# Unit-slot load counting, the first mixer's Tensor-engine work order, and the wait for the small constants

A Trainium2 kernel in raw Bass, reviewed for correctness before it was run.

## The reference

~~~python
import math
import jax
import jax.numpy as jnp
from jax import lax
import numpy as np
D_MODEL = 1024
BATCH = 1
SEQ = 256
DEPTH = 2
HEAD_DIM = 64
N_HEADS = D_MODEL // HEAD_DIM
A_HEADS = N_HEADS // 2
B_HEADS = N_HEADS - A_HEADS
B_KV_HEADS = max(1, B_HEADS // 4)
C_HEADS = N_HEADS
C_KV_HEADS = max(1, C_HEADS // 4)
MIX_WIDTH = N_HEADS * HEAD_DIM
A_PATTERNS = ((128, 1), (512, 4), (2048, 16))
A_BLOCK = 64
B_WINDOW = 128
B_BLOCK = 128
C_BLOCK = 128
GRID_W = 64
ROPE_THETA = 10000.0
ROPE_AXIS_DIM = HEAD_DIM // 2
ALIBI_MAX_BIAS = 8.0
RMS_EPS = 1e-6
MOE_GROUPS = 4
MOE_EXPERTS = 8
MOE_TOP_K = 2
MOE_D_FF = D_MODEL // 4
A_W = A_HEADS * HEAD_DIM
B_QW = B_HEADS * HEAD_DIM
B_KVW = B_KV_HEADS * HEAD_DIM
AB_SPLITS = (A_W, 2 * A_W, 3 * A_W, 3 * A_W + B_QW, 3 * A_W + B_QW + B_KVW)
AB_PROJ = 3 * A_W + B_QW + 2 * B_KVW
C_QW = C_HEADS * HEAD_DIM
C_KVW = C_KV_HEADS * HEAD_DIM
C_SPLITS = (C_QW, C_QW + C_KVW)
C_PROJ = C_QW + 2 * C_KVW
N_EVEN = (DEPTH + 1) // 2
N_ODD = DEPTH // 2
kernel_name = 'hybrid_dilated_window_axial_hmoe'
def _rmsnorm(x, g):
    x32 = x.astype(jnp.float32)
    y = x32 * lax.rsqrt(jnp.mean(x32 * x32, axis=-1, keepdims=True) + RMS_EPS)
    return (y * g.astype(jnp.float32)).astype(x.dtype)
def _alibi_slopes(n):
    return jnp.asarray(2.0 ** (-ALIBI_MAX_BIAS * np.arange(1, n + 1) / n), dtype=jnp.float32)
def _banded_attention(q, k, v, half_window, block, dist_scale, slopes, sink=None):
    b, L, H, hd = q.shape
    hkv = k.shape[2]
    grp = H // hkv
    nblk = -(-L // block)
    lp = nblk * block
    kw = block + 2 * half_window
    qp = jnp.pad(q, ((0, 0), (0, lp - L), (0, 0), (0, 0)))
    pad_k = ((0, 0), (half_window, lp - L + half_window), (0, 0), (0, 0))
    kp = jnp.pad(k, pad_k)
    vp = jnp.pad(v, pad_k)
    key_idx = np.arange(nblk)[:, None] * block + np.arange(kw)[None, :]
    kb = kp[:, key_idx]
    vb = vp[:, key_idx]
    qb = qp.reshape(b, nblk, block, hkv, grp, hd)
    s = jnp.einsum('bnqkgd,bnskd->bnkgqs', qb, kb, preferred_element_type=jnp.float32) * (hd ** -0.5)
    qpos = np.arange(nblk)[:, None] * block + np.arange(block)[None, :]
    kpos = key_idx - half_window
    rel = np.abs(kpos[:, None, :] - qpos[:, :, None])
    valid = (rel <= half_window) & (kpos[:, None, :] >= 0) & (kpos[:, None, :] < L)
    dist = jnp.asarray(rel, dtype=jnp.float32) * dist_scale
    slopes_kg = slopes.reshape(hkv, grp)
    s = s - slopes_kg[None, None, :, :, None, None] * dist[None, :, None, None, :, :]
    s = jnp.where(valid[None, :, None, None], s, -jnp.inf)
    m = jnp.max(s, axis=-1, keepdims=True)
    if sink is not None:
        sink_b = sink.astype(jnp.float32).reshape(hkv, grp)[None, None, :, :, None, None]
        m = jnp.maximum(m, sink_b)
    p = jnp.exp(s - m)
    l = jnp.sum(p, axis=-1, keepdims=True)
    if sink is not None:
        l = l + jnp.exp(sink_b - m)
    o = jnp.einsum('bnkgqs,bnskd->bnqkgd', p.astype(v.dtype), vb, preferred_element_type=jnp.float32)
    o = o / jnp.moveaxis(l[..., 0], -1, 2)[..., None]
    lse = jnp.moveaxis((m + jnp.log(l))[..., 0], -1, 2)
    o = o.reshape(b, lp, H, hd)[:, :L]
    lse = lse.reshape(b, lp, H)[:, :L]
    return o, lse
def _to_strided(t, dil):
    b, S, h, hd = t.shape
    return t.reshape(b, S // dil, dil, h, hd).transpose(0, 2, 1, 3, 4).reshape(b * dil, S // dil, h, hd)
def _from_strided(t, b, dil):
    bd, L = t.shape[0], t.shape[1]
    rest = t.shape[2:]
    t = t.reshape((b, dil, L) + rest)
    t = jnp.moveaxis(t, 1, 2)
    return t.reshape((b, L * dil) + rest)
def _dilated_mixture(q, k, v, slopes):
    b = q.shape[0]
    outs, lses = [], []
    for window, dil in A_PATTERNS:
        half = (window // 2) // dil
        o, lse = _banded_attention(_to_strided(q, dil), _to_strided(k, dil), _to_strided(v, dil),
                                   half, A_BLOCK, float(dil), slopes)
        outs.append(_from_strided(o, b, dil))
        lses.append(_from_strided(lse, b, dil))
    w = jax.nn.softmax(jnp.stack(lses, axis=0), axis=0)
    return jnp.sum(w[..., None] * jnp.stack(outs, axis=0), axis=0)
def _mixer_ab(h, w_in, a_qn, a_kn, b_qn, b_kn, b_sink, w_out):
    b, S, _ = h.shape
    proj = jnp.einsum('bsd,de->bse', h, w_in)
    qa, ka, va, qb, kb, vb = jnp.split(proj, AB_SPLITS, axis=-1)
    qa = _rmsnorm(qa.reshape(b, S, A_HEADS, HEAD_DIM), a_qn)
    ka = _rmsnorm(ka.reshape(b, S, A_HEADS, HEAD_DIM), a_kn)
    va = va.reshape(b, S, A_HEADS, HEAD_DIM)
    qb = _rmsnorm(qb.reshape(b, S, B_HEADS, HEAD_DIM), b_qn)
    kb = _rmsnorm(kb.reshape(b, S, B_KV_HEADS, HEAD_DIM), b_kn)
    vb = vb.reshape(b, S, B_KV_HEADS, HEAD_DIM)
    slopes = _alibi_slopes(A_HEADS + B_HEADS)
    oa = _dilated_mixture(qa, ka, va, slopes[0::2])
    ob, _ = _banded_attention(qb, kb, vb, B_WINDOW, B_BLOCK, 1.0, slopes[1::2], sink=b_sink)
    o = jnp.concatenate([oa.reshape(b, S, A_W), ob.reshape(b, S, B_QW)], axis=-1).astype(h.dtype)
    return jnp.einsum('bse,ed->bsd', o, w_out)
def _axial_rope_tables(seq_len):
    rows = seq_len // GRID_W
    row = jnp.broadcast_to(jnp.arange(rows, dtype=jnp.float32)[:, None], (rows, GRID_W)).reshape(-1)
    col = jnp.broadcast_to(jnp.arange(GRID_W, dtype=jnp.float32)[None, :], (rows, GRID_W)).reshape(-1)
    inv_freq = ROPE_THETA ** (-jnp.arange(0, ROPE_AXIS_DIM, 2, dtype=jnp.float32) / ROPE_AXIS_DIM)
    ang_r = row[:, None] * inv_freq[None, :]
    ang_c = col[:, None] * inv_freq[None, :]
    return jnp.cos(ang_r), jnp.sin(ang_r), jnp.cos(ang_c), jnp.sin(ang_c)
def _rotate(t, cos, sin):
    half = t.shape[-1] // 2
    t1, t2 = t[..., :half], t[..., half:]
    c = cos[None, :, None, :]
    s = sin[None, :, None, :]
    return jnp.concatenate([t1 * c - t2 * s, t2 * c + t1 * s], axis=-1)
def _apply_axial_rope(x, cr, sr, cc, sc):
    x32 = x.astype(jnp.float32)
    out = jnp.concatenate([_rotate(x32[..., :ROPE_AXIS_DIM], cr, sr),
                           _rotate(x32[..., ROPE_AXIS_DIM:], cc, sc)], axis=-1)
    return out.astype(x.dtype)
def _dense_blocked_attention(q, k, v):
    b, S, H, hd = q.shape
    hkv = k.shape[2]
    grp = H // hkv
    nq = S // C_BLOCK
    qb = q.reshape(b, nq, C_BLOCK, hkv, grp, hd).transpose(1, 0, 2, 3, 4, 5)
    def one_block(qblk):
        s = jnp.einsum('bqkgd,bskd->bkgqs', qblk, k, preferred_element_type=jnp.float32) * (hd ** -0.5)
        p = jax.nn.softmax(s, axis=-1)
        o = jnp.einsum('bkgqs,bskd->bqkgd', p.astype(v.dtype), v, preferred_element_type=jnp.float32)
        return o.astype(q.dtype)
    o = lax.map(one_block, qb)
    return o.transpose(1, 0, 2, 3, 4, 5).reshape(b, S, H, hd)
def _mixer_c(h, w_in, qn, kn, w_out):
    b, S, _ = h.shape
    proj = jnp.einsum('bsd,de->bse', h, w_in)
    q, k, v = jnp.split(proj, C_SPLITS, axis=-1)
    q = _rmsnorm(q.reshape(b, S, C_HEADS, HEAD_DIM), qn)
    k = _rmsnorm(k.reshape(b, S, C_KV_HEADS, HEAD_DIM), kn)
    v = v.reshape(b, S, C_KV_HEADS, HEAD_DIM)
    cr, sr, cc, sc = _axial_rope_tables(S)
    q = _apply_axial_rope(q, cr, sr, cc, sc)
    k = _apply_axial_rope(k, cr, sr, cc, sc)
    o = _dense_blocked_attention(q, k, v).reshape(b, S, C_QW)
    return jnp.einsum('bse,ed->bsd', o, w_out)
def _hier_moe(h, wg, bg, we, be, w_gate, w_up, w_down):
    b, S, d = h.shape
    xt = h.reshape(b * S, d)
    pg = jax.nn.softmax(jnp.einsum('nd,dg->ng', xt, wg, preferred_element_type=jnp.float32)
                        + bg.astype(jnp.float32), axis=-1)
    g_idx = jnp.argmax(pg, axis=-1)
    onehot_g = jax.nn.one_hot(g_idx, MOE_GROUPS, dtype=jnp.float32)
    p_grp = jnp.sum(pg * onehot_g, axis=-1)
    logits_e = jnp.einsum('nd,gde->nge', xt, we, preferred_element_type=jnp.float32) + be.astype(jnp.float32)[None]
    sel = jnp.einsum('nge,ng->ne', logits_e, onehot_g)
    pe = jax.nn.softmax(sel, axis=-1)
    top_p, top_i = lax.top_k(pe, MOE_TOP_K)
    top_p = top_p / jnp.sum(top_p, axis=-1, keepdims=True)
    w_e = jnp.sum(top_p[..., None] * jax.nn.one_hot(top_i, MOE_EXPERTS, dtype=jnp.float32), axis=1)
    comb = p_grp[:, None, None] * onehot_g[:, :, None] * w_e[:, None, :]
    y = jnp.zeros((b * S, d), jnp.float32)
    for g in range(MOE_GROUPS):
        a = jnp.einsum('nd,edf->nef', xt, w_gate[g], preferred_element_type=jnp.float32)
        u = jnp.einsum('nd,edf->nef', xt, w_up[g], preferred_element_type=jnp.float32)
        act = jax.nn.silu(a) * u * comb[:, g, :, None]
        y = y + jnp.einsum('nef,efd->nd', act.astype(xt.dtype), w_down[g], preferred_element_type=jnp.float32)
    return y.reshape(b, S, d).astype(h.dtype)
def setup_inputs(seed: int = 0) -> dict:
    key = jax.random.key(seed)
    ks = jax.random.split(key, 21)
    def nrm(k, shape, scale):
        return jax.random.normal(k, shape, jnp.float32) * scale
    def gain(k, shape):
        return 1.0 + 0.02 * jax.random.normal(k, shape, jnp.float32)
    return {
        'x': nrm(ks[0], (BATCH, SEQ, D_MODEL), 1.0),
        'mix_norm': gain(ks[1], (DEPTH, D_MODEL)),
        'ffn_norm': gain(ks[2], (DEPTH, D_MODEL)),
        'ab_w_in': nrm(ks[3], (N_EVEN, D_MODEL, AB_PROJ), D_MODEL ** -0.5),
        'a_q_norm': gain(ks[4], (N_EVEN, HEAD_DIM)),
        'a_k_norm': gain(ks[5], (N_EVEN, HEAD_DIM)),
        'b_q_norm': gain(ks[6], (N_EVEN, HEAD_DIM)),
        'b_k_norm': gain(ks[7], (N_EVEN, HEAD_DIM)),
        'b_sink': nrm(ks[8], (N_EVEN, B_HEADS), 0.5),
        'ab_w_out': nrm(ks[9], (N_EVEN, MIX_WIDTH, D_MODEL), MIX_WIDTH ** -0.5),
        'c_w_in': nrm(ks[10], (N_ODD, D_MODEL, C_PROJ), D_MODEL ** -0.5),
        'c_q_norm': gain(ks[11], (N_ODD, HEAD_DIM)),
        'c_k_norm': gain(ks[12], (N_ODD, HEAD_DIM)),
        'c_w_out': nrm(ks[13], (N_ODD, C_QW, D_MODEL), C_QW ** -0.5),
        'moe_group_w': nrm(ks[14], (DEPTH, D_MODEL, MOE_GROUPS), D_MODEL ** -0.5),
        'moe_group_b': nrm(ks[15], (DEPTH, MOE_GROUPS), 0.01),
        'moe_expert_w': nrm(ks[16], (DEPTH, MOE_GROUPS, D_MODEL, MOE_EXPERTS), D_MODEL ** -0.5),
        'moe_expert_b': nrm(ks[17], (DEPTH, MOE_GROUPS, MOE_EXPERTS), 0.01),
        'moe_w_gate': nrm(ks[18], (DEPTH, MOE_GROUPS, MOE_EXPERTS, D_MODEL, MOE_D_FF), D_MODEL ** -0.5),
        'moe_w_up': nrm(ks[19], (DEPTH, MOE_GROUPS, MOE_EXPERTS, D_MODEL, MOE_D_FF), D_MODEL ** -0.5),
        'moe_w_down': nrm(ks[20], (DEPTH, MOE_GROUPS, MOE_EXPERTS, MOE_D_FF, D_MODEL), MOE_D_FF ** -0.5),
    }
def reference(x, mix_norm, ffn_norm, ab_w_in, a_q_norm, a_k_norm, b_q_norm, b_k_norm, b_sink, ab_w_out,
              c_w_in, c_q_norm, c_k_norm, c_w_out, moe_group_w, moe_group_b, moe_expert_w, moe_expert_b,
              moe_w_gate, moe_w_up, moe_w_down):
    for layer in range(DEPTH):
        i = layer // 2
        h = _rmsnorm(x, mix_norm[layer])
        if layer % 2 == 0:
            x = x + _mixer_ab(h, ab_w_in[i], a_q_norm[i], a_k_norm[i], b_q_norm[i], b_k_norm[i],
                              b_sink[i], ab_w_out[i])
        else:
            x = x + _mixer_c(h, c_w_in[i], c_q_norm[i], c_k_norm[i], c_w_out[i])
        h = _rmsnorm(x, ffn_norm[layer])
        x = x + _hier_moe(h, moe_group_w[layer], moe_group_b[layer], moe_expert_w[layer], moe_expert_b[layer],
                          moe_w_gate[layer], moe_w_up[layer], moe_w_down[layer])
    return x
_drawn_inputs = setup_inputs
def setup_inputs(seed=0):
    import zlib
    import numpy as np
    out = dict(_drawn_inputs(seed))
    spreads = {}
    factors = {'a_q_norm': 4.461,
     'a_k_norm': 4.843,
     'b_q_norm': 4.103,
     'b_k_norm': 5.337,
     'c_q_norm': 6.049,
     'c_k_norm': 5.5,
     'moe_group_b': 4.681}
    for name, (base, spread) in spreads.items():
        noise = np.random.default_rng([zlib.crc32(name.encode()), seed]).standard_normal(out[name].shape)
        drawn = base * np.exp(spread * noise) if base else spread * noise
        out[name] = jnp.asarray(drawn.astype(out[name].dtype))
    for name, factor in factors.items():
        out[name] = (out[name] * factor).astype(out[name].dtype)
    return out
~~~

## The kernel before

This version failed with a data race:

~~~text
RaceCondition: Single-core race (core 0)
READ(small) without proper synchronization with prior op WRITE(small) that updates small_inputs_loaded to 16, but this READ only waited on small_inputs_loaded >= 0. The prior op is SDMA packets on HWDGE queue of SP (qSPDynamicHW) engines 0,1,2,3,4,5,6,7,8,9,10,11,12,13,14,15 (#6 on engine 0).
Prior Instruction I-74 :  SP DMACopy out=[dt.float32@small_set+32:[[1912, 128], [1, 1880]]] in=[dt.float32@in_small_set+32:[[1912, 128], [1, 1880]]] queue=qSPDynamicHW mode=Copy oob_is_err=True cce_op=AluOpType.bypass single_packet=False ant_dge_precooked=True  update:S[small_inputs_loaded]+=16
Current Instruction I-1400 :  PE Matmult wait:S[squares_added]>=1 out=[dt.float32@banks_set+2560:[[4096, 128], [1, 1]]] in=[dt.float32@small_set+288:[[1912, 128], [1, 1]], dt.float32@heads_set:[[2048, 128], [1, 128]]] start_tensor_calc=True stop_tensor_calc=True tile_size=(128, 128) tile_position=(0, 0) 
~~~

Parts that the change does not touch are left out, as marked.

~~~python
from contextlib import ExitStack
import numpy as np
import concourse.bass as bass
from concourse import mybir
ALU = mybir.AluOpType
ACT = mybir.ActivationFunctionType
F32 = mybir.dt.float32
I32 = mybir.dt.int32
AX = mybir.AxisListType.X
P = 128
D = 1024
SEQ = 256
NT = SEQ // P
NC = D // P
HD = 64
HEADS = 16
PAIRS = HEADS // 2
A_HEADS = B_HEADS = 8
GRID_W = 64
EPS = 1e-6
GROUPS, PER_GROUP = 4, 8
EXPERTS = GROUPS * PER_GROUP
DFF = 256
NR = GROUPS + EXPERTS
SLOTS = 32
ROUNDS = SEQ // SLOTS
BATCH = 4
BATCHES = EXPERTS // BATCH
HALF = 512
FAR = 1e30
UNIT = 2048
LOW, HIGH = 16, 4
STAGE = BATCH
PER_BATCH = 3 * STAGE
PER_ROUND = 3 * EXPERTS
LOOP = 4
BEFORE_EXTRA = 4
SLABS = (9, 6)
OUTS = 4
S_GAIN = 0
S_IDENT = S_GAIN + 4 * NC
S_TRI = S_IDENT + P
S_ONES = S_TRI + P
S_IOTA = S_ONES + P
S_REV4 = S_IOTA + P
S_REV32 = S_REV4 + GROUPS
S_BASE = S_REV32 + EXPERTS
S_HEADG = S_BASE + EXPERTS
S_GQ = S_HEADG + 4
S_GK = S_GQ + HD
S_SINK = S_GK + HD
S_RB = S_SINK + B_HEADS
S_RW = S_RB + 2 * NR
S_ROPE = S_RW + 2 * NC * NR
S_ALL = S_ROPE + 4 * NT * HD
T_DIST, T_MA, T_MB, T_ALL = 0, NT * SEQ, 2 * NT * SEQ, 3 * NT * SEQ
def shape_constants():
# ... lines 58 to 60 left out
    t[:, S_ONES:S_ONES + P] = 1.0
    t[:, S_IOTA:S_IOTA + P] = np.arange(P)[None]
    t[:, S_REV4:S_REV4 + GROUPS] = np.arange(GROUPS, 0, -1)[None]
    t[:, S_REV32:S_REV32 + EXPERTS] = np.arange(EXPERTS, 0, -1)[None]
    t[:, S_BASE:S_BASE + EXPERTS] = SLOTS * np.arange(EXPERTS)[None]
    tok = np.arange(NT)[None, :] * P + np.arange(P)[:, None]
    inv_freq = np.float32(10000.0) ** (-np.arange(0, 32, 2, dtype=np.float32) / np.float32(32))
    cos, sin = [], []
    for axis in ((tok // GRID_W), (tok % GRID_W)):
        ang = (axis.astype(np.float32)[..., None] * inv_freq).astype(np.float32)
        cos += [np.cos(ang), np.cos(ang)]
        sin += [-np.sin(ang), np.sin(ang)]
    rope = t[:, S_ROPE:S_ALL].reshape(P, 4, NT, HD)
    for i in range(2):
        rope[:, 2 * i] = np.concatenate(cos, -1)
        rope[:, 2 * i + 1] = np.concatenate(sin, -1)
    return t
def distance_tables():
    q = (np.arange(NT)[None, :, None] * P + np.arange(P)[:, None, None])
    k = np.arange(SEQ)[None, None, :]
    dist = np.abs(q - k)
    count = (dist <= 64).astype(int)
    for window, dil in ((512, 4), (2048, 16)):
        count = count + ((dist % dil == 0) & (dist <= window // 2))
    t = np.zeros((P, T_ALL), np.float32)
    t[:, T_DIST:T_MA] = dist.reshape(P, -1)
    t[:, T_MA:T_MB] = np.where(count > 0, -np.log(np.maximum(count, 1)), FAR).reshape(P, -1)
    t[:, T_MB:T_ALL] = np.where(dist <= 128, 0.0, FAR).reshape(P, -1)
    return t
def slope(i):
    return float(np.float32(2.0 ** (-8.0 * (i + 1) / HEADS)))
SLAB_PLAN = [
    [("heads", 0, 0, 0), ("keys", 2, 0, 1), ("values", 4, 0, None),
     ("heads", 1, 2, 0), ("keys", 3, 2, 1), ("values", 5, 256, None),
     ("heads", 6, 4, 2), ("shared2", 8, 4, 3), ("heads", 7, 6, 2)],
    [("shared4", 4, 0, "k"), ("values", 5, 0, None),
     ("heads", 0, 0, "q"), ("heads", 1, 2, "q"), ("heads", 2, 4, "q"), ("heads", 3, 6, "q")],
]
def first_unit(layer, part):
    at = 0 if layer == 0 else SLABS[0] + OUTS + PER_ROUND
    return at + {"in": 0, "out": SLABS[layer], "experts": SLABS[layer] + OUTS}[part]
UNITS = first_unit(1, "experts") + PER_ROUND
def place_units():
    free = {s: (-1, None) for s in range(LOW)}
    loads = [0] * (LOW + HIGH)
    where = []
    for layer in range(2):
        outs, experts = first_unit(layer, "out"), first_unit(layer, "experts")
        high = {s: (outs - 0.5, "heads") for s in range(LOW, LOW + HIGH)}
        for n in range(first_unit(layer, "in"), experts + PER_ROUND):
            may = dict(free)
            if experts <= n < experts + PER_ROUND - LOW:
                may.update(high)
            s = min(may, key=lambda k: (may[k][0], k))
            loads[s] += 1
            where.append((s, loads[s], may[s][1]))
            seen = experts - 0.5 if outs <= n < experts else n
            (high if s >= LOW else free)[s] = (seen, n)
    return where
WHERE = place_units()
def hybrid_moe_kernel(nc, xT_d, small_d, dist_d, ab_in, ab_out, c_in, c_out, gate_d, up_d, down_d, out_d):
    with ExitStack() as ctx:
        def sb(name, shape, dt=F32):
            return ctx.enter_context(nc.sbuf_tensor(name, shape, dt))
        def sem(name):
            return ctx.enter_context(nc.semaphore(name))
        low = [sb(f"ring{i}", [P, UNIT]) for i in range(LOW)]
        shared = sb("shared", [P, HIGH * UNIT])
        xT = sb("xT", [P, NC, SEQ])
        hT = sb("hT", [P, NC, SEQ])
        heads = sb("heads", [P, NC, SEQ])
        desk = sb("desk", [P, 2560])
        small = sb("small", [P, S_ALL])
        neg_sink = sb("neg_sink", [P, B_HEADS])
        mean = sb("mean", [P, NT])
        rstd = sb("rstd", [P, NT])
        head_eps = sb("head_eps", [P, NT])
        newton = sb("newton", [P, 2, NT * 4])
        head_ss = sb("head_ss", [P, NT * 4])
        head_rs = sb("head_rs", [P, NT * 4])
        negmax = sb("negmax", [P, 2, NT])
        rowsum = sb("rowsum", [P, 2, NT])
        rowinv = sb("rowinv", [P, 2, NT])
        sink_e = sb("sink_e", [P, 2, NT])
        logit = sb("logit", [P, NT, NR])
        r_g = sb("r_g", [P, 6, NT, GROUPS])
        r_s = sb("r_s", [P, 12, NT])
        rank = sb("rank", [P, 2, NT])
        first_slot = sb("first_slot", [P, 2, NT])
# ... lines 150 to 155 left out
        banks = ctx.enter_context(nc.psum_tensor("banks", [P, 8, HALF], F32))
        ring = low + [shared[:, i * UNIT:(i + 1) * UNIT] for i in range(HIGH)]
        def ring_of(n):
            s = WHERE[n][0]
            return low[s][:, :] if s < LOW else shared[:, (s - LOW) * UNIT:(s - LOW + 1) * UNIT]
        gains = small[:, S_GAIN:S_IDENT].rearrange("p (m c) -> p m c", c=NC)
        ident = small[:, S_IDENT:S_IDENT + P]
# ... lines 163 to 172 left out
        VW = 640
# ... lines 174 to 201 left out
        Y = [6, 7, 0, 1]
        s_gain = sem("gains_loaded")
        s_x = [sem(f"x_loaded{i}") for i in range(4)]
        s_w0 = [sem(f"first_slab_loaded{i}") for i in range(4)]
        s_small = sem("small_inputs_loaded")
        s_unit = [sem(f"unit_loaded{i}") for i in range(LOW + HIGH)]
        s_used = sem("units_used")
        s_prep = sem("pool_prepared")
# ... lines 210 to 221 left out
        s_hT_ps = sem("headT_in_psum")
        s_hT = sem("headT_ready")
        s_sc_ps = sem("scores_in_psum")
        s_sc = sem("scores_max_ready")
# ... lines 226 to 246 left out
        class Signals:
            def __init__(self, name):
                self.unit = s_unit if name == "main" else [sem(f"extra_unit{i}") for i in range(LOW)]
                self.used = s_used if name == "main" else sem("extra_units_used")
                self.slots = sem(name + "_slots_ready")
# ... lines 252 to 270 left out
        class Main:
# ... lines 272 to 280 left out
            def arrived(self, eng, step, place, stage):
                for j in range(STAGE):
                    s, turn, _ = WHERE[self.unit0 + PER_BATCH * place + STAGE * stage + j]
                    eng.wait_ge(s_unit[s], 16 * turn)
            def used(self, step, place, stage):
                return self.unit0 + PER_BATCH * place + STAGE * (stage + 1)
        class Extra:
            sig, slot = extra, slot_extra
            def __init__(self, layer, rnd):
                self.layer = layer
                self.before = (ROUNDS - 1) * layer - 1 + rnd
                self.round = self.before
                self.turns = self.before * (PER_ROUND // LOW) + 1
            def index(self, step, place):
                return self.before * BATCHES + 1 + (LOOP * step + place)
            def weights(self, place, stage, j):
                return low[(PER_BATCH * place + STAGE * stage + j) % LOW][:, :]
            def arrived(self, eng, step, place, stage):
                for j in range(STAGE):
                    k = PER_BATCH * place + STAGE * stage + j
                    eng.wait_ge(extra.unit[k % LOW],
                                16 * (k // LOW + 1) + 16 * (LOOP * PER_BATCH // LOW) * step + 16 * self.turns)
            def used(self, step, place, stage):
                return (PER_BATCH * place + STAGE * (stage + 1)) + LOOP * PER_BATCH * step + LOW * self.turns
        PER_SLOTS = 6
        def after(eng, s, count):
            if not isinstance(count, int) or count > 0:
                eng.wait_ge(s, count)
        def start_signals(eng, per_batch):
            for s, count in per_batch:
                eng.sem_inc(s, count)
        def extra_rounds(eng, layer, one_round, counts):
            eng.wait_ge(s_most, layer + 1)
            most = eng.value_load(most_i[0:1, 0:1], min_val=0, max_val=SEQ)
            with eng.If(most > SLOTS):
                eng.wait_ge(main.combined, (BATCHES - 1) * layer + BEFORE_EXTRA)
                eng.wait_ge(main.out_a, BATCHES * layer + BEFORE_EXTRA)
                eng.wait_ge(main.out_v, BATCHES * layer + BEFORE_EXTRA)
                eng.wait_ge(main.chain, 8 * (BATCHES * layer + BEFORE_EXTRA))
                with eng.Fori(1, ROUNDS) as rnd:
                    one_round(Extra(layer, rnd))
                eng.wait_ge(extra.combined, (ROUNDS - 1) * BATCHES * (layer + 1) + 1)
                eng.wait_ge(extra.used, (ROUNDS - 1) * PER_ROUND * (layer + 1) + LOW)
                eng.wait_ge(extra.chain, 8 * ((ROUNDS - 1) * BATCHES * (layer + 1) + 1))
            with eng.Else():
                for s, count in counts:
                    eng.sem_inc(s, (ROUNDS - 1) * count)
        def per_round(per_batch):
            return [(s, BATCHES * count) for s, count in per_batch]
        def all_batches(eng, layer, batch, one_round, counts):
            rd = Main(layer)
            for b in range(BATCHES):
                if b == BEFORE_EXTRA:
                    extra_rounds(eng, layer, one_round, counts)
                batch(rd, 0, b)
        def loop_batches(eng, rd, batch):
            with eng.Fori(0, BATCHES // LOOP) as step:
                for place in range(LOOP):
                    batch(rd, step, place)
        def pair_place(layer, i):
            if layer == 1:
                return i // 2, (HD * (i // 2),) * 2
            if i < A_HEADS // 2:
                return i, (2 * HD * i, 2 * HD * i + HD)
            g = (2 * i - A_HEADS) // 4
            return 4 + g, (512 + HD * g,) * 2
        QK_SLAB = [[1, 4, 7, 8], [2, 3, 4, 5]]
        V_SLAB = [[2, 5, 7, 7], [1, 1, 1, 1]]
        SLAB_BANK = [[6, 7, 6, 7, 6, 7, 6, 7, 6], [2, 3, 6, 7, 6, 7]]
        OPEN = [[0], [0, 1]]
        def order_of_mixer_0():
            parts = [("slab", s, part) for s in range(1, SLABS[0]) for part in range(4)]
            out = [("sums", 0, 0)]
            def fill(count):
                for _ in range(count):
                    what, s, part = parts.pop(0)
                    out.append((what, s, part))
                    if part == 2:
                        out.append(("turn", s - 1, 0))
            def left_over(n):
                out.extend([("turn", SLABS[0] - 1, 0)] if n == 0 else [])
            fill(8)
            out.append(("turn", 2, 0))
            out.append(("turn", 1, 0)) if ("turn", 1, 0) not in out else None
            fills = [(3, 3), (3, 3), (3, 3), (2, 2), (1, 1), (0, 0), (0, 0), (0, 0)]
            rows = {5: [(0, 0)], 6: [(0, 1), (0, 2)], 7: [(0, 3), (0, 4)]}
            for i in range(PAIRS):
                if i:
                    out.append(("turn_prob", i - 1, 0))
                out.append(("scores", i, 0))
                fill(fills[i][0])
                for g, k in rows.get(i, []):
                    out.append(("project", g, k))
                if i:
                    out.append(("prob_values", i - 1, 0))
                fill(fills[i][1])
                if i == 4:
                    left_over(0)
                if i == 5:
                    out.append(("residual", 0, 0))
            assert not parts
            return out
        def order_of_mixer_1():
            out = [("sums", 0, 0), ("rotate", 0, 0)]
            out += [("slab", 2, part) for part in range(4)]
            out += [("turn", 0, 0), ("rotate", 2, 0)]
            out += [("slab", 3, part) for part in range(4)]
            out += [("slab", 4, 0), ("slab", 4, 1), ("turn", 2, 0)]
            middle = {
                0: ([("slab", 4, 2), ("slab", 4, 3), ("rotate", 3, 0)], [("slab", 5, 0), ("slab", 5, 1)]),
                1: ([("slab", 5, 2), ("slab", 5, 3)], [("turn", 3, 0), ("rotate", 4, 0)]),
                2: ([("residual", 0, 0), ("project", 0, 0)], [("turn", 4, 0)]),
                3: ([("project", 0, 1)], [("rotate", 5, 0)]),
                4: ([("project", 0, 2)], [("turn", 5, 0)]),
                5: ([("project", 0, 3)], []),
                6: ([("project", 0, 4)], []),
                7: ([("project", 0, 5)], []),
            }
            for i in range(PAIRS):
                if i:
                    out.append(("turn_prob", i - 1, 0))
                out.append(("scores", i, 0))
                out += middle[i][0]
                if i:
                    out.append(("prob_values", i - 1, 0))
                out += middle[i][1]
            return out
        def order_of_tail(layer):
            done = 5 if layer == 0 else 6
            out = [("residual", 1, 0)] + [("project", 1, k) for k in range(3)] + [("turn_prob", PAIRS - 1, 0)]
            out += [("project", 1, k) for k in range(3, 6)] + [("prob_values", PAIRS - 1, 0)]
            out += [("project", 0, k) for k in range(done, 7)] + [("project", 1, 6)]
            out += [("project", 0, 7), ("project", 1, 7)]
            return out
        ORDER = [order_of_mixer_0() + order_of_tail(0), order_of_mixer_1() + order_of_tail(1)]
        TURNS = [[], []]
        for lay in range(2):
            for s, (kind, _, tile, g) in enumerate(SLAB_PLAN[lay]):
                if kind in ("heads", "keys", "shared2"):
                    TURNS[lay].append((s, kind, tile, g, 0))
                elif kind == "shared4":
                    TURNS[lay] += [(s, kind, tile, g, 0), (s, kind, tile + 2, g, 1)]
        def turns_before(layer, slab):
            return (len(TURNS[0]) if layer else 0) + sum(t[0] < slab for t in TURNS[layer])
# ... lines 425 to 427 left out
        NORMED = [(lay, s) for lay in range(2) for s in range(SLABS[lay]) if SLAB_PLAN[lay][s][0] != "values"]
# ... lines 429 to 442 left out
        def _(sp):
# ... lines 444 to 450 left out
            def load(n, src):
                s, turn, was = WHERE[n]
                if was == "heads":
                    sp.wait_ge(s_att, PAIRS * (1 if n < first_unit(1, "in") else 2))
                elif was is not None:
                    sp.wait_ge(s_used, was + 1)
                sp.dma_start(ring_of(n), src).then_inc(s_unit[s], 16)
            for layer in range(2):
                for s in range(layer == 0, SLABS[layer]):
                    load(first_unit(layer, "in") + s, (ab_in, c_in)[layer][s])
                    if layer == 0 and s == 1:
                        sp.dma_start(small[:, S_IDENT:S_ALL], small_d[:, S_IDENT:S_ALL]).then_inc(s_small, 16)
                        sp.dma_start(dist, dist_d[:, :]).then_inc(s_small, 16)
                for s in range(OUTS):
                    load(first_unit(layer, "out") + s, (ab_out, c_out)[layer][s])
                weights = (gate_d, up_d, down_d)
                def load_round(rd):
                    sp.wait_ge(extra.used, LOW * rd.turns)
                    for k in range(PER_ROUND):
                        if k >= LOW:
                            sp.wait_ge(extra.used, LOW * rd.turns + k - LOW + 1)
                        e = BATCH * (k // PER_BATCH) + k % STAGE
                        sp.dma_start(low[k % LOW][:, :], weights[k % PER_BATCH // STAGE][layer, e])\
                            .then_inc(extra.unit[k % LOW], 16)
                for k in range(PER_ROUND):
                    if k == PER_BATCH * BEFORE_EXTRA:
                        extra_rounds(sp, layer, load_round, [(u, 16 * PER_ROUND // LOW) for u in extra.unit])
                    e = BATCH * (k // PER_BATCH) + k % STAGE
                    load(first_unit(layer, "experts") + k, weights[k % PER_BATCH // STAGE][layer, e])
# ... lines 480 to 484 left out
        def _(pool):
# ... lines 486 to 490 left out
            pool.wait_ge(s_gain, 16)
            pool.wait_ge(s_small, 32)
            G = nc.gpsimd
            for c in (0, 2):
                link(G.tensor_scalar(head_g[:, c:c + 1], head_g[:, c:c + 1], -1.0, None, ALU.mult))
            for c in (1, 3):
                link(G.tensor_scalar(head_g[:, c:c + 1], head_g[:, c:c + 1], 8.0, None, ALU.mult))
            G.tensor_scalar(neg_sink[:, :], sink, -1.0, None, ALU.mult).then_inc(s_prep, 1)
            def table(h):
                if h >= 2:
# ... lines 501 to 503 left out
                b = bias[:, h % 2, :, :].rearrange("p t k -> p (t k)")
                link(G.tensor_scalar(b, dist[:, T_DIST:T_DIST + HALF], slope(i), None, ALU.mult))
                G.tensor_tensor(b, b, dist[:, mask:mask + HALF], ALU.add).then_inc(s_bias, 1)
            table(0)
            table(1)
            for l in range(2):
                G.tensor_tensor(router_w[:, l, :, :], router_w[:, l, :, :],
                                gains[:, 2 * l + 1, :].unsqueeze(2).to_broadcast([P, NC, NR]), ALU.mult)\
                    .then_inc(s_prep, 1)
            for i, (g, scale) in enumerate(((gq_bc, -1.0), (gk_bc, 8.0))):
                link(G.tensor_scalar(g, g, scale, None, ALU.mult))
                for t in range(NT):
                    cos = rope[:, 2 * i, t, :]
                    G.tensor_tensor(cos, cos, g, ALU.mult).then_inc(s_prep, 1)
                    for b in range(2):
                        sin = rope[:, 2 * i + 1, t, :].rearrange("p (a b j) -> p a b j", a=2, b=2)[:, :, b, :]
                        G.tensor_tensor(sin, sin, g.rearrange("p (a b j) -> p a b j", a=2, b=2)[:, :, 1 - b, :],
                                        ALU.mult).then_inc(s_prep, 1)
            for h in range(2, HEADS):
                table(h)
        PREP = 1 + 2 + 2 * NT * 3
        @block.tensor
        def _(pe):
            def slab_weights(layer, s):
                return ring_of(first_unit(layer, "in") + s).rearrange("p (c n) -> p c n", c=NC)
            def slab_arrived(layer, s):
                where, turn, _ = WHERE[first_unit(layer, "in") + s]
                pe.wait_ge(s_unit[where], 16 * turn)
            def open_slabs(layer):
                for c in range(NC):
                    if c % 2 == 0:
                        pe.wait_ge(s_h, 4 * layer + c // 2 + 1)
                        if layer == 0:
                            pe.wait_ge(s_w0[c // 2], 16)
                    for s in OPEN[layer]:
                        if layer and c == 0:
                            slab_arrived(layer, s)
                        for t in range(NT):
                            ins = pe.matmul(bank2(SLAB_BANK[layer][s], NT)[:, t, :], hT[:, c, t * P:(t + 1) * P],
                                            slab_weights(layer, s)[:, c, :], start=(c == 0 and t == 0),
                                            stop=(c == NC - 1), skip_group_check=True)
                        if c == NC - 1:
                            ins.then_inc(s_used, 1)
            def sums(layer):
                pe.wait_ge(s_presum, layer + 1)
                for t in range(NT):
                    ins = pe.matmul(bank(5)[:, t:t + 1], first_sq[:, t * P:(t + 1) * P], ones[:, 0:1],
                                    start=True, stop=True)
                ins.then_inc(s_ms_ps, 1)
            def slab(layer, s, part):
                if part == 0:
                    b = SLAB_BANK[layer][s]
                    if b in SLAB_BANK[layer][:s]:
                        slab_read(pe, layer, max(k for k in range(s) if SLAB_BANK[layer][k] == b))
                    elif layer:
                        pe.wait_ge(s_sqx, 4 * 2 * layer + 4)
                    slab_arrived(layer, s)
                w = slab_weights(layer, s)
                t = part // 2
                for c in range(NC // 2 * (part % 2), NC // 2 * (part % 2 + 1)):
                    ins = pe.matmul(bank2(SLAB_BANK[layer][s], NT)[:, t, :], hT[:, c, t * P:(t + 1) * P], w[:, c, :],
                                    start=(c == 0), stop=(c == NC - 1))
                if part == 3:
                    ins.then_inc(s_used, 1)
            def turn(layer, s):
                done = turns_before(layer, s)
                k = norm_slabs_before(layer, s) % 2
                for (ts, _, _, _, part) in TURNS[layer]:
                    if ts != s:
                        continue
                    pe.wait_ge(s_slab, norm_slabs_before(layer, s) + 1)
                    if done:
                        pe.wait_ge(s_hT, done)
                    else:
                        pe.wait_ge(s_small, 32)
                    if done == turns_before(layer, 0):
                        pe.wait_ge(s_rstd, 2 * layer + 1)
                    for c in range(2):
                        for t in range(NT):
                            src = head_rows(layer, s, k, part)[:, t, c * P:(c + 1) * P]
                            ins = pe.transpose(bank2(5, 2)[:, c, t * P:(t + 1) * P], src, ident)
                    ins.then_inc(s_hT_ps, 1)
                    done += 1
            def scores(layer, i):
                g = HEADS * layer + 2 * i
                kt, _ = pair_place(layer, i)
                if i % 2 == 0:
                    pe.wait_ge(s_hT, turns_before(layer, QK_SLAB[layer][i // 2] + 1))
                if layer == 0:
                    after(pe, s_sc, NT * g)
                elif i:
                    pe.wait_ge(s_p, g)
                else:
                    pe.wait_ge(s_sqx, 4 * 2 * layer + 4)
                for t in range(NT):
                    for r in range(2):
                        rows = slice(r * HD, (r + 1) * HD)
                        ins = pe.matmul(bank2(r, NT)[:, t, :], heads[rows, i, t * P:(t + 1) * P], keysT[rows, kt, :],
                                        start=True, stop=True)
                        if t == NT - 1:
                            ins.then_inc(s_sc_ps, 1)
            def turn_prob(layer, i):
                if layer and i == 0:
                    slab_read(pe, layer, 0)
                    slab_read(pe, layer, 1)
                for r in range(2):
                    g = HEADS * layer + 2 * i + r
                    pe.wait_ge(s_norm, g + 1)
                    if i:
                        pe.wait_ge(s_pT, g - 1)
                    for c in range(NT):
                        for t in range(NT):
                            ins = pe.transpose(bank2(2 + r, NT)[:, c, t * P:(t + 1) * P],
                                               prob[:, r, t, c * P:(c + 1) * P], ident)
                    ins.then_inc(s_pT_ps, 1)
            def prob_values(layer, i):
                pe.wait_ge(s_pT, HEADS * layer + 2 * i + 2)
                pe.wait_ge(s_val, values_before(layer, V_SLAB[layer][i // 2] + 1))
                after(pe, s_att, PAIRS * layer + i)
                _, cols = pair_place(layer, i)
                for c in range(NT):
# ... lines 625 to 627 left out
                ins.then_inc(s_pv_ps, 1)
            def residual(layer, g):
                if g == 0:
                    for s in range(SLABS[layer] - 2, SLABS[layer]):
                        slab_read(pe, layer, s)
                elif layer == 0:
# ... lines 634 to 653 left out
            def router(layer):
                TB = {(0, 0): 2, (1, 0): 3, (0, 1): 5, (1, 1): 2}
# ... lines 656 to 694 left out
            def batch(rd, step, place):
# ... lines 696 to 698 left out
                if sig is main and place == 0:
                    pe.wait_ge(s_tok, NT * (rd.layer + 1))
                after(pe, sig.out_a, g)
                after(pe, sig.out_v, g)
                for c in range(NC):
                    for t in range(NT):
# ... lines 705 to 708 left out
                pe.wait_ge(s_most, rd.layer + 1)
                after(pe, sig.scatter, g)
                after(pe, sig.hidden, g)
                for stage in range(2):
                    rd.arrived(pe, step, place, stage)
# ... lines 714 to 741 left out
                for c in range(NC):
# ... lines 743 to 746 left out
                    if last and c % 2 == 1:
                        ins.then_inc(s_y, 1)
                    elif not last and c == 0:
                        ins.then_inc(sig.used, STAGE)
                    elif not last and c == NC - 1:
                        ins.then_inc(sig.combined, 1)
                    elif last and c == 0:
# ... lines 754 to 756 left out
            start_signals(pe, extra.by_pe)
            pe.sem_inc(extra.used, LOW)
            for layer in range(2):
                open_slabs(layer)
                for what, i, part in ORDER[layer]:
                    if what == "sums":
                        sums(layer)
                    elif what == "slab":
                        slab(layer, i, part)
                    elif what == "turn":
                        turn(layer, i)
                    elif what == "scores":
                        scores(layer, i)
                    elif what == "turn_prob":
                        turn_prob(layer, i)
                    elif what == "prob_values":
                        prob_values(layer, i)
                    elif what == "residual":
                        residual(layer, i)
                    elif what == "project":
                        project(layer, i, part)
# ... lines 778 to 781 left out
        def _(act):
            A = nc.scalar
# ... lines 784 to 812 left out
            def take_heads(layer, s):
                i = turns_before(layer, s)
                for (ts, kind, tile, g, _) in TURNS[layer]:
# ... lines 816 to 821 left out
                    A.activation(dst[:, tile:tile + 2, :], bank2(5, 2), ACT.Copy,
                                 scale=1.0 if layer else head_g[:, g:g + 1]).then_inc(s_hT, 1)
                    i += 1
            def exponentials(layer, h):
# ... lines 826 to 837 left out
            def take_probT(layer, i):
                for r in range(2):
                    act.wait_ge(s_pT_ps, HEADS * layer + 2 * i + r + 1)
                    after(act, s_pv_ps, PAIRS * layer + i)
                    A.activation(probT[:, r, :, :], bank2(2 + r, NT), ACT.Copy).then_inc(s_pT, 1)
            def take_att(layer, i):
                act.wait_ge(s_pv_ps, PAIRS * layer + i + 1)
                A.activation(attT[:, i, :], bank(4)[:, 0:SEQ], ACT.Copy).then_inc(s_att, 1)
            def router(layer):
                m = 2 * layer + 1
                TB = [2, 3, 5, 2]
# ... lines 849 to 873 left out
            def batch(rd, step, place):
                sig, g = rd.sig, rd.index(step, place)
                act.wait_ge(sig.used, rd.used(step, place, 0))
                after(act, sig.hidden, g)
                A.activation(silu, bank(4)[:, 0:DFF], ACT.Silu).then_inc(sig.silu, 1)
                act.wait_ge(sig.turned, g + 1)
# ... lines 880 to 893 left out
            for layer in range(2):
# ... lines 895 to 897 left out
                for what, i, part in ORDER[layer]:
                    if what == "slab" and part == 3:
                        slab(layer, i)
                    elif what == "turn":
                        take_heads(layer, i)
                    elif what == "scores":
# ... lines 904 to 913 left out
        def _(dve):
            n = [0]
            V = nc.vector
# ... lines 917 to 920 left out
            def inverse_root(y, v, k):
                half, cube = newton[:, 0, 0:k], newton[:, 1, 0:k]
                link(V.tensor_scalar(half.bitcast(I32), v.bitcast(I32), 1, None, ALU.logical_shift_right))
                link(V.tensor_scalar(y.bitcast(I32), half.bitcast(I32), -1.0, float(0x5f3759df), ALU.mult, ALU.add))
                for _ in range(3):
# ... lines 926 to 928 left out
            def inverse_rms(m):
# ... lines 930 to 933 left out
                if m % 2 == 0:
                    link(V.tensor_scalar(head_eps[:, :], mean[:, :], HD * EPS, None, ALU.mult))
                dve.sem_inc(s_rstd, 1)
            def begin(layer):
                for cp in range(4):
                    if layer == 0:
# ... lines 940 to 942 left out
                        for c in (2 * cp, 2 * cp + 1):
                            ins = V.tensor_scalar(hT[:, c, :], xT[:, c, :], gains[:, 0, c:c + 1], None, ALU.mult)
                        ins.then_inc(s_h, 1)
                    else:
# ... lines 947 to 1046 left out
            def normalise_prob(layer, h):
# ... lines 1048 to 1052 left out
                for t in range(NT):
                    ins = V.tensor_scalar(prob[:, b, t, :], prob[:, b, t, :], rowinv[:, b, t:t + 1], None, ALU.mult)
                ins.then_inc(s_norm, 1)
            def take_residual(layer):
# ... lines 1057 to 1063 left out
            def router(layer):
                G = [r_g[:, i, :, :] for i in range(6)]
                E = [r_e[:, i, :, :] for i in range(8)]
                S = [r_s[:, i, :] for i in range(12)]
# ... lines 1068 to 1106 left out
            def router_weights(layer):
                G5 = r_g[:, 5, :, :]
                S = [r_s[:, i, :] for i in range(12)]
                dve.wait_ge(s_re, 2 * layer + 2)
                link(V.tensor_reduce(S[7], G5, AX, ALU.add))
                link(V.tensor_scalar(S[8], S[6], 1.0, None, ALU.add))
                link(V.tensor_tensor(S[9], S[8], S[7], ALU.mult))
                link(V.reciprocal(weight[:, 0, :], S[9]))
# ... lines 1115 to 1121 left out
            def begin_round(rd):
                sig, links = rd.sig, [0]
                def then(ins):
                    links[0] += 1
                    ins.then_inc(sig.slots, 1)
                    dve.wait_ge(sig.slots, PER_SLOTS * rd.round + links[0])
                after(dve, sig.chain, 8 * rd.index(0, 0))
                lo, both = flat(inside[:, 0, :, :]), flat(inside[:, 1, :, :])
                fr, fs = flat(rank[:, :, :]), flat(rd.slot[:, :, :])
                if sig is extra:
                    then(V.tensor_scalar(fr, fr, -float(SLOTS), None, ALU.add))
                    then(V.tensor_scalar(lo, fr, 0.0, None, ALU.is_ge))
                    then(V.scalar_tensor_tensor(both, fr, float(SLOTS), lo, ALU.is_lt, ALU.mult))
                    then(V.tensor_scalar(lo, both, -1.0, 1.0e6, ALU.add, ALU.mult))
# ... lines 1136 to 1141 left out
            def batch(rd, step, place):
                sig, g, slot = rd.sig, rd.index(step, place), rd.slot
                dve.wait_ge(sig.slots, PER_SLOTS * (rd.round + 1))
                after(dve, sig.chain, 8 * g)
                after(dve, sig.gather_ps, 2 * g)
                for t in range(NT):
                    V.tensor_scalar(onehot[:, 1, t, :], iota, slot[:, 0, t:t + 1], None, ALU.is_equal)\
                        .then_inc(sig.chain, 1)
                dve.wait_ge(sig.chain, 8 * g + 2)
# ... lines 1151 to 1154 left out
                if sig is main and place == 0:
                    largest_count(rd.layer)
                    router_weights(rd.layer)
                after(dve, sig.turned, g)
                dve.wait_ge(sig.onehot, g + 1)
                for t in range(NT):
# ... lines 1161 to 1167 left out
                fs = flat(slot[:, :, :])
                V.tensor_scalar(fs, fs, -float(P), None, ALU.add).then_inc(sig.chain, 2)
                for h in range(2):
                    dve.wait_ge(sig.gather_ps, 2 * g + h + 1)
# ... lines 1172 to 1237 left out
def kernel(**inputs):
# ... lines 1239 to 1256 left out
    args = [nc.dram_tensor(name, a.shape, F32, kind="ExternalInput").ap() for name, a in arrays.items()]
    out = nc.dram_tensor("out_xT", (P, NC, SEQ), F32, kind="ExternalOutput").ap()
    hybrid_moe_kernel(nc, *args, out)
    r = run_bass_kernel_spmd(nc, [arrays], core_ids=[0])
    y = np.asarray(r.results[0]["out_xT"])
    return np.ascontiguousarray(y.transpose(1, 0, 2).reshape(D, SEQ).T)[None]
~~~

## The change

The kernel streams weight units through a ring of SBUF slots while the Tensor engine interleaves projection slabs, head transposes, attention and the output projection. This version counts slot 0's loads from the first one that signals `unit_loaded0`, because the opening slab signals through its own four semaphores. It regroups the first mixer's slab parts so that each pair's heads, and the residual seed, come before the work that uses them. The wait for the small constants moves into the first row-sum matmul, their first reader on that engine.

~~~diff
--- before.py
+++ after.py
@@ -101,9 +101,9 @@
     return at + {"in": 0, "out": SLABS[layer], "experts": SLABS[layer] + OUTS}[part]
 UNITS = first_unit(1, "experts") + PER_ROUND
 def place_units():
     free = {s: (-1, None) for s in range(LOW)}
-    loads = [0] * (LOW + HIGH)
+    loads = [-1] + [0] * (LOW + HIGH - 1)
     where = []
     for layer in range(2):
         outs, experts = first_unit(layer, "out"), first_unit(layer, "experts")
         high = {s: (outs - 0.5, "heads") for s in range(LOW, LOW + HIGH)}
@@ -356,29 +356,26 @@
                     what, s, part = parts.pop(0)
                     out.append((what, s, part))
                     if part == 2:
                         out.append(("turn", s - 1, 0))
-            def left_over(n):
-                out.extend([("turn", SLABS[0] - 1, 0)] if n == 0 else [])
             fill(8)
             out.append(("turn", 2, 0))
-            out.append(("turn", 1, 0)) if ("turn", 1, 0) not in out else None
-            fills = [(3, 3), (3, 3), (3, 3), (2, 2), (1, 1), (0, 0), (0, 0), (0, 0)]
+            fills = [(3, 3), (3, 3), (3, 3), (3, 2), (1, 0), (0, 0), (0, 0), (0, 0)]
             rows = {5: [(0, 0)], 6: [(0, 1), (0, 2)], 7: [(0, 3), (0, 4)]}
             for i in range(PAIRS):
                 if i:
                     out.append(("turn_prob", i - 1, 0))
                 out.append(("scores", i, 0))
                 fill(fills[i][0])
+                if i == 5:
+                    out.append(("residual", 0, 0))
                 for g, k in rows.get(i, []):
                     out.append(("project", g, k))
                 if i:
                     out.append(("prob_values", i - 1, 0))
                 fill(fills[i][1])
                 if i == 4:
-                    left_over(0)
-                if i == 5:
-                    out.append(("residual", 0, 0))
+                    out.append(("turn", SLABS[0] - 1, 0))
             assert not parts
             return out
         def order_of_mixer_1():
             out = [("sums", 0, 0), ("rotate", 0, 0)]
@@ -545,8 +542,10 @@
                         if c == NC - 1:
                             ins.then_inc(s_used, 1)
             def sums(layer):
                 pe.wait_ge(s_presum, layer + 1)
+                if layer == 0:
+                    pe.wait_ge(s_small, 32)
                 for t in range(NT):
                     ins = pe.matmul(bank(5)[:, t:t + 1], first_sq[:, t * P:(t + 1) * P], ones[:, 0:1],
                                     start=True, stop=True)
                 ins.then_inc(s_ms_ps, 1)
@@ -571,12 +570,9 @@
                 for (ts, _, _, _, part) in TURNS[layer]:
                     if ts != s:
                         continue
                     pe.wait_ge(s_slab, norm_slabs_before(layer, s) + 1)
-                    if done:
-                        pe.wait_ge(s_hT, done)
-                    else:
-                        pe.wait_ge(s_small, 32)
+                    after(pe, s_hT, done)
                     if done == turns_before(layer, 0):
                         pe.wait_ge(s_rstd, 2 * layer + 1)
                     for c in range(2):
                         for t in range(NT):
~~~

## The check

The check is the build for the chip, then a run in the instruction-level simulator with its race detector on. The run must end, and the outputs must be finite and agree with the reference within bounds. The ways it can end:

A. it passes
B. a data race: two accesses to the same memory (SBUF, PSUM or DRAM) that nothing orders, a PSUM bank conflict among them
C. a semaphore race: a wait that different increments can meet, or an increment or clear that is not ordered with a wait and can change what the wait sees
D. deadlock or hang: instructions wait on each other for ever, whether the build finds the cycle, the simulator stops, or the run times out
E. NaN or inf turns up in an output or on the way
F. wrong values: finite, but they differ from the reference by more than the check allows
G. a read of memory that was never written or still holds another tile's data, or an access out of bounds
H. the build refuses the kernel: no space, an operand or instruction that the hardware rules do not allow, or a check of the builder such as low-precision accumulation
I. the chip stops the program with an error

## The review, before the run

**Reported race.** `sums(0)` is the first PE reader of `small` (`ones`, and later `ident`). It now runs `pe.wait_ge(s_small, 32)`. Two DMAs add 16 each, so 32 means both have landed. SP issues them after slab 1 with no visible blocking wait before them, so no cycle arises. Dropping the wait in `turn` is safe because `("sums", 0, 0)` is first in the order. Pool has its own wait for 32.

**Bank 5, sums to first turn.** With `done == 0`, `after` emits nothing. `pe.wait_ge(s_rstd, 1)` still orders the transposes after DVE has read the sums. Later turns wait `s_hT >= done`.

**Slot counts.** `range(layer == 0, ...)` skips unit 0, and `open_slabs(0)` waits on `s_w0`, never on `s_unit[0]`.
- With `loads[0] = -1`, unit 0 has turn 0.
- Units 1 to 15 take slots 1 to 15 at turn 1.
- Unit 16 returns to slot 0 at turn 1 and waits for 16, which its own DMA supplies. The old count waited for 32 with one load issued.
- The list still has 20 entries. A load that reuses a ring unit waits `s_used >= was + 1`, so a slot never has two loads in flight.
- The extra rounds use separate `extra.unit` semaphores.

**Mixer 0 order.** There are 32 slab parts: `fill(8)` plus 6+6+6+5+1 = 24, so `assert not parts` holds.
- Turns 0 and 1 precede scores 0. Turns 3 and 4 fall in pair 1, before scores 2.
- Pair 3 emits 7.2, turn 6, 7.3, 8.0, prob_values 2, 8.1, 8.2, turn 7. Scores 4 needs `turns_before(0, 8)` = 6, now met. The old fills put turn 7 after scores 4, which would have been a cycle.
- Pair 4 emits 8.3 and then turn 8. Scores 6 needs 7 turns, also met.
- Each effective turn appears once. The turns for slabs 2 and 5 are empty.

**Residual and projections.** `residual(0)` waits for slabs 7 and 8 to be read from banks 7 and 6. Slab 8 ends in pair 4, and the residual is now in pair 5 before `project(0, 0)`. The tail adds rows 5 to 7 of half 0 and all of half 1. Every projection follows its `prob_values`.

**Double buffers.** `head_rows` alternates by normalised slab. Slab 8 (index 6) reuses slab 6's buffer (index 4), and turn 6 precedes 8.3. Slab 7 (index 5) reuses slab 4's, and turn 4 is in pair 1. Slab banks 6 and 7 wait through `slab_read` for s-2. Score banks 0 and 1 wait `s_sc >= 4i`. In `turn_prob`, `s_pT >= g-1` frees banks 2 and 3, and `s_att` frees bank 4.

**PSUM flags.** `open_slabs` starts only at c = 0, t = 0, so the second half of the bank finds clear bits and overwrites. This is the shared-bank idiom in the Trainium skill's "PSUM — Partial Sum Buffer". In `slab`, the second half's start follows a finished group, so only bits are cleared and the data stays.

**Mixer 1.** It is unchanged. Turns 0 and 2 precede scores 0, and turns 3, 4 and 5 precede scores 2, 4 and 6. The residual in pair 2 follows slab 5, provided the slabs are read out at part 3.

**Other engines.** ACT walks the same `ORDER`, so its waits concern work PE has already queued. Moving 8.3 before prob_values 3 adds no backward dependency.

**Build, shapes and numerics.** The edit adds no shape, dtype or allocation. The previous version had already built and reached the simulator. The arithmetic is untouched.

**Least trusted.** The DVE main loop and the output-unit release in `project` are not shown. Layer 0 runs `project(1, 5)` before `project(0, 5)`, so releasing unit 11 on half 1 alone would be a race. `seen = experts - 0.5` suggests the release comes only at the end. Nothing after the first PE matmul was cleared by the earlier run, which leaves room for a further ordering fault.

A 52%, B 16%, C 4%, D 14%, E 2%, F 7%, G 3%, H 1%, I 1%

Forecast: A

## The result

The version passed the check.

## Why

**The reported race.** The earlier run settles this place. It stopped on a PE `Matmult` that read `small_set+288` and wrote `banks_set+2560`.
- Offset 288 is `S_ONES` (32 + 128 + 128), and 2560 is bank 5 (5 × 512). The instruction is therefore the `ones` matmul of `sums(0)`.
- It waited only for `squares_added`, while the SP copy into `small` was unordered with it.
- The earlier version did hold a wait for the constants, but in `turn`, which follows `("sums", 0, 0)` in `ORDER`.
- Now `sums` runs `pe.wait_ge(s_small, 32)` for layer 0 before that read. Later PE reads of `ident` and `ones` follow it in program order.
- The count 32 is the whole total: the copies of `small` and `dist` add 16 each. A wait for 16 could be met by parts of both copies (not run).

**Slot 0's count.** Unit 0 is never issued by `load`, because the loop is `range(layer == 0, SLABS[layer])`.
- With `loads = [-1] + ...`, unit 0 gets turn 0 and unit 16, the next in slot 0, gets turn 1. `arrived` then waits for 16, which unit 16's own load supplies.
- With the old start of 0 the wait would have been 32. In code order, PE stands in the first stage of the first expert batch (units 13 to 16). SP has issued unit 16, and its next load into slot 0 waits `s_used >= 17`.
- `s_used` stands at 13 after nine slabs and four output units (the count `used` starts from; the output release itself is in lines left out), and passes 16 only once PE finishes that stage. PE waits for SP and SP for PE: a hang by itself (not run, since the race came first; the hang at scores 4 below also comes earlier in PE's order).

**Heads before scores.** `scores(0, 4)` waits for `turns_before(0, 8)`, which is 6 (slabs 0, 1, 3, 4, 6, 7).
- The new `(3, 2)` for pair 3 pops 7.2, 7.3, 8.0, then 8.1, 8.2. Part 8.2 appends turn 7, so that turn precedes scores 4.
- The old `(2, 2)` stopped at 8.1. Scores 4 then stood before turn 7 on the same engine and waited for a count that turn 7 leads to: a hang (not run).
- Both versions pop 8 + 24 = 32 parts, so the assertion could not tell them apart.
- Turn 8 comes in pair 4, before scores 6, which need 7 turns.

**Residual before projection.** In pair 5 `("residual", 0, 0)` now precedes `project(0, 0)`. Its `slab_read` waits cover slabs 7 and 8, the last users of banks 7 and 6. The old list put `project(0, 0)` first. What that would have done depends on lines left out, and it was not run.

**Bank 5 after the change in `turn`.** With `done == 0`, `after` emits nothing. The `s_rstd` wait of 1 remains, so the first transposes into bank 5 follow DVE's work on the sums.

**What the evidence does not settle.** The slot count, the fills and the residual's place were never tried one at a time, so their need rests on counting. How an output unit is released when `project(1, 5)` comes before `project(0, 5)` stands in lines left out. The pass shows only that no fault was reported there. It also does not show whether the drawn inputs ran the extra rounds or took their `Else` branch.

## On a chip

The Trainium skill's "ScalarE: Activation LUTs" describes the chip's functions as table fits, with `exp` measured up to 165 ULP off; that is an error against the true function, and nothing shown settles how closely the simulated numbers match a chip. How much margin the passing outputs had, and how long the run takes on a chip, rests on nothing shown.

## The review in hindsight

The forecast was right. The step that decided it was to go past the reported race and count the other edits. Unit 16's wait dropped from 32 to 16, and turn 7 moved ahead of scores 4, which "would have been a cycle" under the old fills. Two latent hangs were thus seen to be closed.

One phrase is inexact: "Nothing after the first PE matmul was cleared by the earlier run". `open_slabs(0)` issues 16 matmuls (8 chunks × 2 token tiles) before `sums(0)`, so the raced read was the first matmul of `sums`, not the first on the engine. The conclusion drawn from it, that later ordering was untested, still stood.

The places named as least trusted, the DVE main loop and the release of output units, proved harmless to this check, and the lines that could have closed them are left out above.

## What to carry to other kernels

When a race report names a missing wait, find the first reader in program order on that engine and put the wait there; a wait at a later reader does not cover it. Where two copies that can be in flight together share one semaphore, a count below their sum does not show that a given one has landed.

A first failure hides what lies behind it, so after an edit to a work order or a ring count, replay the whole list with numbers. Check that each count waited for is supplied by something earlier in the same queue, or by an engine that can get there without waiting, directly or through others, for anything later in this queue. An assertion that every part was used says nothing about their order.
